# A change to a kernel

A Trainium2 kernel in raw Bass. Each change is traced through the code before it is run; then its result is given, and at the end why.

## The inputs

From the reference program:

~~~python
D_MODEL = 1024
BATCH = 1
SEQ = 512
DEPTH = 1
HEAD_DIM = 64
NA_HEADS = 8
NA_WIDTH = NA_HEADS * HEAD_DIM
NA_ROWS = 8
NA_COLS = 16
GRID_W = 64
DIL_PAIRS = ((128, 1), (512, 4), (2048, 16))
NB_GROUPS = len(DIL_PAIRS)
NB_HEADS_PER_GROUP = 4
NB_HEADS = NB_GROUPS * NB_HEADS_PER_GROUP
NB_WIDTH = NB_HEADS * HEAD_DIM
ALIBI_MAX_EXP = 8.0
LOCAL_QBLOCK = 64
D_FF = 2816
N_IN = 3 * NA_WIDTH + 3 * NB_WIDTH + 2 * D_MODEL
NORM_EPS = 1e-6
ATTN_SCALE = HEAD_DIM ** -0.5
DEPTH_2 = 2
CHUNK = 64
Q_BLOCK = 128
N_MIXERS = 4
GW = D_MODEL // N_MIXERS
HG = GW // HEAD_DIM
CG = GW // HG
DQ = HEAD_DIM // 2
RW_DECAY_RANK = 32
RW_A_RANK = 32
RW_GATE_RANK = 64
RW_GN_EPS = 64e-5
SG_CHUNK = 128
FFN_CONV = 3
ROPE_THETA = 10000.0
EPS = 1e-6
NEG_INF = -1e30
A_SIZES = [GW, GW, GW, RW_DECAY_RANK, RW_A_RANK, RW_GATE_RANK]
B_SIZES = [GW, GW, GW]
C_SIZES = [GW, GW]
D_SIZES = [GW, GW, GW, HG]
GROUP_COLS = [sum(A_SIZES), sum(B_SIZES), sum(C_SIZES), sum(D_SIZES)]
def setup_inputs(seed=0):
    out = dict(first_inputs(seed))
    for name, value in second_inputs(seed + 1).items():
        if name != "x":
            out[name + "_2"] = value
    return out
def setup_inputs(seed=0):
    import zlib
    import numpy as np
    out = dict(_drawn_inputs(seed))
    spreads = {}
    factors = {'ffn2_post_g': 3.532,
     'ada_b_2': 2.67,
     'norm1_g_2': 4.674,
     'norm2_g_2': 4.237,
     'rw_w0_2': 4.168,
     'rw_w_up_2': 4.879,
     'rw_a0_2': 8.0,
     'rw_k_k_2': 200.0,
     'rw_k_a_2': 8.0,
     'rw_ln_g_2': 64.0,
     'rw_ln_b_2': 200.0,
     'df_lam_q1_2': 43.882,
     'df_lam_k1_2': 42.815,
     'df_lam_q2_2': 8.0,
     'df_lam_k2_2': 64.0,
     'df_q_g_2': 8.0,
     'df_k_g_2': 8.0,
     'df_sub_g_2': 200.0,
     'sg_b_2': 23.163,
     'sg_ln_g_2': 35.69,
     'sg_ln_b_2': 64.0,
     'fx_q_g_2': 67.842,
     'fx_k_g_2': 65.933,
     'fx_f_b_2': 34.454,
     'ffn_conv_b_2': 22.806}
    for name, (base, spread) in spreads.items():
        noise = np.random.default_rng([zlib.crc32(name.encode()), seed]).standard_normal(out[name].shape)
        drawn = base * np.exp(spread * noise) if base else spread * noise
        out[name] = jnp.asarray(drawn.astype(out[name].dtype))
    for name, factor in factors.items():
        out[name] = (out[name] * factor).astype(out[name].dtype)
    return out
~~~

## The kernel

This version passes the check below. Parts that the changes do not touch are left out, as marked.

~~~python
from contextlib import ExitStack, contextmanager
import numpy as np
import concourse.bass as bass
from concourse import mybir
F32 = mybir.dt.float32
F32R = mybir.dt.float32r
ALU = mybir.AluOpType
ACT = mybir.ActivationFunctionType
AX = mybir.AxisListType
P = 128
T = 512
NT = T // P
D = 1024
KD = D // P
# ... lines 15 to 25 left out
class Counts:
# ... lines 27 to 40 left out
    def mark(self, sem, name):
        self.value[sem] = self.value.get(sem, PRIME) + 1
        self.names[self.scope + name] = (sem, self.value[sem])
        if self.stream:
            self.names[self.scope + self.of(self.stream, self.now, name)] = (sem, self.value[sem])
        return self.sems[sem], 1
    def done(self, name, back=0):
        if not self.known or back > self.now:
            return self.sems["pe"], PRIME
        full = self.scope + name
        if self.stream:
            turn = self.scope + self.of(self.stream, self.now - back, name)
            full = turn if turn in self.known else full
        sem, value = self.known[full if full in self.known else name]
        return self.sems[sem], value
    def mine(self, sem):
        return self.sems[sem], self.value.get(sem, PRIME)
# ... lines 58 to 60 left out
def by_time(x, n):
    return x[:, n * P:n * P + P]
# ... lines 63 to 81 left out
class Machine:
    def __init__(self, nc, ctx, m):
# ... lines 84 to 88 left out
        sem = lambda n: ctx.enter_context(nc.semaphore(n))
# ... lines 90 to 93 left out
        self.const_landed, self.mats_landed = sem("columns_landed"), sem("matrices_landed")
# ... lines 95 to 98 left out
        self.bank = [ctx.enter_context(nc.psum_tensor(f"bank{b}", [P, 512], F32)) for b in range(8)]
# ... lines 100 to 108 left out
        self.sq = self.alias("h_squares", [P, KD, T], F32, self.places["h_hi"])
# ... lines 110 to 143 left out
        for i in range(first, s.passes if after is None else after):
            self.m.turn(s.name, i)
            for j in range(s.body):
                one(i, j)
        self.m.turn("", 0)
    def act_hi(self, act, s, i, j, layer=0):
        slot = (s.first + j) % RAW
        act.wait_ge(self.landed[slot], s.turn(i, j, layer) * 16 + 16)
        act.wait_ge(self.chunk_done, s.number(i, j, layer) + (PRIME + 1 - HI))
        act.activation(self.whi[slot][:, :], self.raw[slot][:, :], ACT.Copy).then_inc(self.hi_made, 1)
    def pool_stream(self, pool, s, layer=0, part=None, head=0):
        def one(i, j):
            kt = s.chunks[j][3]
            slot, lo = (s.first + j) % RAW, (s.first + j) % LO
            pool.wait_ge(self.hi_made, s.number(i, j, layer) + (PRIME + 1))
            pool.wait_ge(self.chunk_done, s.number(i, j, layer) + (PRIME + 1 - LO))
            pool.tensor_tensor(self.wlo[lo][:, 0:kt * P], self.raw[slot][:, 0:kt * P],
                               self.whi[slot][:, 0:kt * P].bitcast(F32), ALU.subtract).then_inc(self.lo_made, 1)
        if part is not None:
            for j in part:
                one(0, j)
        else:
            for j in range(head, s.body):
                one(0, j)
            self.run(pool, s, one, 1)
    def chunk_ready(self, eng, s, i, j, layer=0):
        eng.wait_ge(self.chunk_done, s.number(i, j, layer) + (PRIME + 1))
    def pe_tile(self, pe, s, j, k, bank, hi, lo, first, last):
        wh, wl = self.whi[(s.first + j) % RAW], self.wlo[(s.first + j) % LO]
        b = slice(k * P, k * P + P)
        pe.matmul(bank[:, :], wh[:, b], hi[:, k, :], start=first, stop=False)
        pe.matmul(bank[:, :], wh[:, b], lo[:, k, :], start=False, stop=False)
        return pe.matmul(bank[:, :], wl[:, b], hi[:, k, :], start=False, stop=last)
    def pe_part(self, pe, s, j, bank, hi, lo, part, parts):
        at = [KD * n // parts for n in (part, part + 1)]
        if part == 0:
            pe.wait_ge(self.lo_made, s.number(0, j, 0) + (PRIME + 1))
        for k in range(*at):
            ins = self.pe_tile(pe, s, j, k, bank, hi, lo, k == 0, k == KD - 1)
        if part == parts - 1:
            ins.then_inc(self.chunk_done, 1)
    def pe_chunk(self, pe, s, i, j, bank, hi, lo, layer=0, first=True, last=True, tiles=None, order=None, amid=None):
        order = range(s.chunks[j][3]) if order is None else order
        pe.wait_ge(self.lo_made, s.number(i, j, layer) + (PRIME + 1))
        for n, k in enumerate(order):
            if amid is not None and n == len(order) // 2:
                amid()
            if tiles is not None:
                for name in [tiles(k)] if isinstance(tiles(k), str) else tiles(k):
                    pe.wait_ge(*self.m.done(name))
            ins = self.pe_tile(pe, s, j, k, bank, hi, lo, first and n == 0, last and n == len(order) - 1)
        ins.then_inc(self.chunk_done, 1)
    def pe_two(self, pe, s, banks, hi, lo, layer, tiles, lag=3):
        for k in range(KD + lag):
            if k < KD:
                if k == 0:
                    pe.wait_ge(self.lo_made, s.number(0, 0, layer) + (PRIME + 1))
                pe.wait_ge(*self.m.done(tiles(k)))
                ins = self.pe_tile(pe, s, 0, k, banks[0], hi, lo, k == 0, k == KD - 1)
                if k == KD - 1:
                    ins.then_inc(self.chunk_done, 1)
            if k >= lag:
                if k == lag:
                    pe.wait_ge(self.lo_made, s.number(0, 1, layer) + (PRIME + 1))
                ins = self.pe_tile(pe, s, 1, k - lag, banks[1], hi, lo, k == lag, k == KD + lag - 1)
        ins.then_inc(self.chunk_done, 1)
    def rms_act(self, act, nm, src, ready, sq=None, landed=None):
        m, sq = self.m, self.sq if sq is None else sq
        for k in range(KD):
            if ready is not None:
                act.wait_ge(*m.done(ready(k)))
            if landed is not None and k % 2 == 0:
                act.wait_ge(landed[k // 2], 16)
            if k == 0:
                act.activation(self.tmp[2][:, 0:1], self.eps, ACT.Sqrt).then_inc(*m.mark("act", f"{nm}.table"))
            act.activation(sq[:, k, :], src[:, k, :], ACT.Square).then_inc(*m.mark("act", f"{nm}.sq{k}"))
        act.wait_ge(*m.done(f"{nm}.sum{KD - 1}"))
        act.activation(self.tmp[2][:, 0:P], self.bank[7][:, 0:P], ACT.Sqrt, bias=self.eps, scale=1.0 / D).then_inc(*m.mark("act", f"{nm}.std"))
    def rms_pe(self, pe, nm, sq=None):
        m, sq = self.m, self.sq if sq is None else sq
# ... lines 224 to 232 stand in the diff
        if k == 0:
            pe.wait_ge(self.mats_landed, 16)
        for t in range(NT):
            x = pe.matmul(self.bank[7][32 * t:32 * t + 32, 0:P], self.ones[:, 0:32], by_time(sq[:, k, :], t),
                          start=k == 0, stop=k == KD - 1)
        x.then_inc(*m.mark("pe", f"{nm}.sum{k}"))
    def spread_pe(self, pe, nm):
        m = self.m
        pe.wait_ge(*m.done(f"{nm}.rows"))
        for t in range(NT):
            row = self.ident[:, 32 * t:32 * t + 1].to_broadcast([P, P])
            x = pe.matmul(by_time(self.bank[6], t), row, self.tmp[3][:, 0:P], start=True, stop=True)
        x.then_inc(*m.mark("pe", f"{nm}.rstd"))
    def rms_dve(self, dve, nm):
        m = self.m
        dve.wait_ge(*m.done(f"{nm}.std"))
        dve.reciprocal(self.tmp[3][:, 0:P], self.tmp[2][:, 0:P]).then_inc(*m.mark("dve", f"{nm}.rows"))
        dve.wait_ge(*m.done(f"{nm}.rstd"))
    def post_dve(self, dve, nm, gain, half, h=None, h_gain=None):
        m = self.m
        self.rms_dve(dve, nm)
        for k in range(KD + 1):
            if k < KD:
                t = self.tmp[4 + k % 4]
                dve.scalar_tensor_tensor(t[:, :], self.f[:, k, :], gain(k), self.bank[6][:, :], ALU.mult, ALU.mult).then_inc(*m.mark("dve", f"{nm}.t{k}"))
                dve.wait_ge(*m.done(f"{nm}.t{k}"))
                dve.scalar_tensor_tensor(self.x[:, k, :], t[:, :], half, self.x[:, k, :], ALU.mult, ALU.add).then_inc(*m.mark("dve", f"{nm}.x{k}"))
            if h is not None and k:
                self.bare_lo(dve, h, h_gain, k - 1)
        dve.wait_ge(*m.mine("dve"))
    def halve_dve(self, dve, nm, columns):
        dve.tensor_scalar(columns, columns, 0.5, None, ALU.mult).then_inc(*self.m.mark("dve", f"{nm}.halved"))
        dve.wait_ge(*self.m.done(f"{nm}.halved"))
    def shared_post_dve(self, dve, nm, gain, h=None, h_gain=None):
        m = self.m
        self.rms_dve(dve, nm)
        for k in range(KD + 2):
            if k < KD:
                t = self.tmp[4 + k % 4]
                if k >= 4 and k % 2:
                    dve.wait_ge(*m.done(f"{nm}.x{k - 4}"))
                dve.scalar_tensor_tensor(t[:, :], self.f[:, k, :], gain(k), self.bank[6][:, :], ALU.mult, ALU.mult).then_inc(*m.mark("dve", f"{nm}.t{k}"))
                if k % 2 == 0:
                    dve.wait_ge(*m.done(f"{nm}.t{k}"))
                    dve.tensor_tensor(self.x[:, k, :], t[:, :], self.x[:, k, :], ALU.add).then_inc(*m.mark("dve", f"{nm}.x{k}"))
            if h is not None and k >= 2:
                dve.wait_ge(*m.done(f"{nm}.x{k - 2}"))
                self.bare_lo(dve, h, h_gain, k - 2)
        dve.wait_ge(*m.mine("dve"))
        dve.wait_ge(*m.done(f"{nm}.x{KD - 1}"))
    def shared_post_pool(self, pool, nm):
        m = self.m
        for k in range(1, KD, 2):
            pool.wait_ge(*m.done(f"{nm}.t{k}"))
            pool.tensor_tensor(self.x[:, k, :], self.tmp[4 + k % 4][:, :], self.x[:, k, :], ALU.add).then_inc(*m.mark("pool", f"{nm}.x{k}"))
    def bare_lo(self, dve, nm, gain, k):
        dve.wait_ge(*self.m.done(f"{nm}.hh{k}"))
        dve.scalar_tensor_tensor(self.hl[:, k, :], self.x[:, k, :], gain(k), self.hh[:, k, :].bitcast(F32), ALU.mult, ALU.subtract).then_inc(*self.m.mark("dve", f"{nm}.h{k}"))
    def bare_act(self, act, nm, ready, gain, following, landed=None, weights=None):
        m = self.m
        for k in range(KD):
            if ready is not None:
                act.wait_ge(*m.done(ready(k)))
            if weights is not None and k == 0:
                self.act_hi(act, weights, 0, 0)
            if landed is not None and k % 2 == 0:
                act.wait_ge(landed[k // 2], 16)
            act.activation(self.hh[:, k, :], self.x[:, k, :], ACT.Copy, scale=gain(k)).then_inc(*m.mark("act", f"{nm}.hh{k}"))
            if weights is not None and k == 2:
                self.act_hi(act, weights, 0, 1)
        self.act_hi(act, following, 0, 2)
        self.first_squares_act(act, nm)
    def first_squares_act(self, act, nm):
        for k in range(KD):
            act.activation(self.first_squares[:, k, :], self.x[:, k, :], ACT.Square).then_inc(*self.m.mark("act", f"{nm}.sq{k}"))
    def turned_act(self, act, nm, ready, gain, following, source, target):
        m = self.m
        for k in range(KD):
            act.wait_ge(*m.done(ready(k)))
            act.activation(target(self.hh[:, k, :]), source(self.x[:, k, :]), ACT.Copy, scale=gain(k)).then_inc(*m.mark("act", f"{nm}.hh{k}"))
# ... lines 313 to 320 left out
    def bare_std_act(self, act, nm):
        m = self.m
        act.wait_ge(*m.done(f"{nm}.sum{KD - 1}"))
        act.activation(self.tmp[2][:, 0:P], self.bank[7][:, 0:P], ACT.Sqrt, bias=self.eps, scale=1.0 / D).then_inc(*m.mark("act", f"{nm}.std"))
    def bare_factor_dve(self, dve, nm, factor=None, source=lambda x: x, target=lambda x: x):
# ... lines 326 to 329 left out
    def token_factor_pe(self, pe, nm, factor):
        m = self.m
        pe.wait_ge(*m.done(f"{nm}.factor"))
        for c, order in enumerate((by_time, by_class)):
# ... lines 334 to 341 left out
    def pre_dve(self, dve, nm, gain, source=lambda x: x, target=lambda x: x):
# ... lines 343 to 352 left out
    def pre_act(self, act, nm, source=lambda x: x, target=lambda x: x):
# ... lines 354 to 377 left out
        self.pair, self.keys, self.at, self.wide, self.bank, self.bank_at = pair, keys, at, wide, bank, bank_at
# ... lines 379 to 382 left out
class PairAttention:
    def __init__(self, mc, nm, units, q, k, v, z, pt, turned, o_banks, evac, q_ready, v_ready, hi, lo, staged, table):
        self.mc, self.nm, self.units = mc, nm, units
# ... lines 386 to 395 left out
        mc, m, nm, units = self.mc, self.mc.m, self.nm, self.units
# ... lines 397 to 411 left out
        mc, m, nm, units = self.mc, self.mc.m, self.nm, self.units
# ... lines 413 to 457 left out
    def turn_out(self, eng, mine, n):
        mc, m, nm = self.mc, self.mc.m, self.nm
        for name, by, bank, dst, src, pars in self.evac:
            if by != mine:
# ... lines 462 to 467 left out
            if mine == "act":
# ... lines 469 to 472 left out
        mc, m, nm = self.mc, self.mc.m, self.nm
# ... lines 474 to 481 left out
        mc, m, nm = self.mc, self.mc.m, self.nm
# ... lines 483 to 498 left out
    def rows_dve(self, dve, n):
        mc, m, nm = self.mc, self.mc.m, self.nm
# ... lines 501 to 503 left out
        for par in range(2):
# ... lines 505 to 507 left out
            for k, (first, last, table, scale) in enumerate(u.sums):
# ... lines 509 to 513 left out
                dve.tensor_tensor_reduce(self.z[n % 3][:, par, p.at:p.at + w],
                                         mc.bank[p.bank[par]][:, p.bank_at:p.bank_at + w], table(par), scale[par], 3e38,
                                         ALU.add, ALU.min, low[:, c:c + 1]).then_inc(
                                             *m.mark("dve", f"{nm}.z{n}.{par}"))
            if len(u.sums) == 2:
                dve.wait_ge(*m.mine("dve"))
# ... lines 520 to 522 left out
        mc, m, nm = self.mc, self.mc.m, self.nm
# ... lines 524 to 531 left out
    def dve(self, dve, begun):
# ... lines 533 to 540 left out
        dve.wait_ge(*m.mine("dve"))
    def pool(self, pool):
        mc, m, nm = self.mc, self.mc.m, self.nm
# ... lines 544 to 556 left out
    def done(self):
        return [f"{self.nm}.lo{self.count - 1}", f"{self.nm}.hi{self.count - 1}"]
class Project:
    def __init__(self, mc, stream, hi, lo, ready, put, order=lambda j, x: x, scale=lambda j: 1.0, blocks=False, tiles=None, factor=None, norm=None, begun=0):
        self.tiles, self.factor, self.norm, self.begun = tiles, factor, norm, begun
        self.mc, self.s, self.hi, self.lo, self.ready, self.put = mc, stream, hi, lo, ready, put
# ... lines 563 to 588 left out
    def empty(self, eng, mine, layer):
        s, mc, m = self.s, self.mc, self.mc.m
        def one(i, j):
            if mine == "act":
                mc.act_hi(eng, s, i, j + AHEAD, layer)
            dst, by = self.put(i, j)
            if by != mine:
# ... lines 596 to 606 left out
            elif mine == "act":
# ... lines 608 to 617 left out
    def done(self):
        return [f"{self.s.name}.out{j}" for j in range(self.s.body)]
class ProjectTokens:
    def __init__(self, mc, stream, hi, lo, ready, v, groups, second=(), factor=None, between={}):
        self.factor, self.between = factor, between
        self.mc, self.s, self.hi, self.lo, self.ready, self.v, self.groups = mc, stream, hi, lo, ready, v, groups
        self.second = second
    def pe(self, pe, layer=0):
        s, mc, m = self.s, self.mc, self.mc.m
# ... lines 627 to 647 left out
    def empty(self, eng, mine, layer):
        s, mc, m = self.s, self.mc, self.mc.m
        for b0, j0, j1, wide, at, order in self.groups:
            for j in range(j0, j1):
                if mine == "act":
# ... lines 653 to 658 left out
            for n in range(NT):
# ... lines 660 to 664 left out
                if mine == "act" and n % 2 == 0:
                    eng.activation(dst, src, ACT.Copy, scale=factor).then_inc(*m.mark("act", f"{s.name}.out{b0 + n}"))
                elif mine == "dve" and n % 2:
# ... lines 668 to 672 left out
    def done(self):
        return [f"{self.s.name}.out{g[0] + n}" for g in self.groups for n in range(NT)]
class LayerProject(Project):
# ... lines 676 to 689 left out
        s, mc, m, b = self.s, self.mc, self.mc.m, self.block
# ... lines 691 to 699 left out
    def dve(self, dve, layer):
        s, mc, m, b = self.s, self.mc, self.mc.m, self.block
        for j in range(s.body):
            if j < 7:
                dve.wait_ge(*m.done(f"{s.name}.now{j}"))
                dve.scalar_tensor_tensor(b.pj[:, j, 1:T], mc.bank[j % 4][:, 0:T - 1], b.col("mu", j), b.pj[:, j, 1:T], ALU.mult, ALU.add).then_inc(*m.mark("dve", f"{s.name}.out{j}"))
# ... lines 706 to 709 left out
class LayerTokens:
    def __init__(self, mc, stream, ready, block):
        self.mc, self.s, self.ready, self.block = mc, stream, ready, block
    def pe(self, pe, layer):
        s, mc, m = self.s, self.mc, self.mc.m
        mc.need(pe, *self.ready)
        def product(out, j, n, i, per, wide, k):
            wh, wl = mc.whi[(s.first + j) % RAW], mc.wlo[(s.first + j) % LO]
            b = slice(i * wide, i * wide + wide)
            hi, lo = by_time(mc.hh[:, k, :], n), by_time(mc.hl[:, k, :], n)
# ... lines 720 to 739 left out
        s, mc, m, v = self.s, self.mc, self.mc.m, self.block.v3
# ... lines 741 to 752 left out
    def dve(self, dve, layer):
        s, mc, m, v = self.s, self.mc, self.mc.m, self.block.v3
# ... lines 755 to 764 left out
        dve.wait_ge(*m.mine("dve"))
# ... lines 766 to 769 left out
    def done(self):
        return [f"{self.s.name}.out{n}" for n in range(6)]
class Modulation:
    def __init__(self, mc, nm, first, ready, ada):
        self.mc, self.nm, self.first, self.ready, self.ada = mc, nm, first, ready, ada
        self.begun = False
    def sp(self, sp, i):
        mc, m = self.mc, self.mc.m
# ... lines 778 to 783 left out
    def dve(self, dve, i, j):
        mc, m = self.mc, self.mc.m
# ... lines 786 to 789 left out
        if j == 3:
            dve.wait_ge(*m.mine("dve"))
            dve.tensor_copy(mc.mod_all[:, i * 4 + self.first:i * 4 + self.first + 4], mc.ada_sum[:, :]).then_inc(
                *m.mark("dve", f"{self.nm}.put"))
            dve.wait_ge(*m.mine("dve"))
class FeedForward:
    def __init__(self, mc, nm, first, ready, ada=(None, None), norm=None):
        self.mc, self.nm, self.ready, self.norm = mc, nm, ready, norm
# ... lines 798 to 805 left out
        self.mc.sp_stream(sp, self.up, arrays, after=lambda i: self.ada_up.sp(sp, i) if i else None, each=begin)
# ... lines 807 to 812 left out
        self.mc.sp_stream(sp, self.down, arrays, after=rows, late=late)
# ... lines 814 to 817 left out
        mc, m, nm = self.mc, self.mc.m, self.nm
# ... lines 819 to 843 left out
        mc, m, nm = self.mc, self.mc.m, self.nm
# ... lines 845 to 863 left out
    def dve(self, dve):
        mc, m, nm = self.mc, self.mc.m, self.nm
# ... lines 866 to 894 left out
        dve.wait_ge(*m.mine("dve"))
class ConvFeedForward(FeedForward):
# ... lines 897 to 907 left out
        mc, m, nm = self.mc, self.mc.m, self.nm
# ... lines 909 to 928 left out
        mc, m, nm = self.mc, self.mc.m, self.nm
# ... lines 930 to 946 left out
    def dve(self, dve, layer):
        mc, m, nm = self.mc, self.mc.m, self.nm
        def up(i, j):
# ... lines 950 to 952 left out
            for back in (1, 2):
                dve.scalar_tensor_tensor(t[:, back:T], mc.bank[j][:, 0:T - back], self.column(f"tap{2 - back}", i * 4 + j), t[:, back:T], ALU.mult, ALU.add).then_inc(*m.mark("dve", f"{nm}.tap{2 - back}{j}"))
                dve.wait_ge(*m.mine("dve"))
# ... lines 956 to 962 left out
        def down(i, j):
            o, part = divmod(j, 3)
            if part == 2:
                mc.chunk_ready(dve, self.down, i, j, layer)
                xs = mc.x[:, i * 4 + o, :]
                dve.scalar_tensor_tensor(xs, mc.bank[o][:, :], self.gate(i * 4 + o), xs, ALU.mult, ALU.add).then_inc(*m.mark("dve", f"{nm}.f{o}"))
        mc.run(dve, self.down, down)
        dve.wait_ge(*m.mine("dve"))
# ... lines 971 to 975 left out
for _n, _w in LAYER_COLUMNS:
    LAYER_AT[_n] = sum(w for _, w in LAYER_COLUMNS[:len(LAYER_AT)])
LAYER_WIDTH = sum(w for _, w in LAYER_COLUMNS)
# ... lines 979 to 999 left out
class SecondBlock:
    def __init__(self, mc, ins, first, n_layer=2):
        self.mc, self.m, self.ins, self.n_layer = mc, mc.m, ins, n_layer
# ... lines 1003 to 1039 left out
        width = sum(w for _, w in SHARED)
# ... lines 1041 to 1067 left out
        m, mc, ins = self.m, self.mc, self.ins
# ... lines 1069 to 1075 left out
        m, mc, ins = self.m, self.mc, self.ins
# ... lines 1077 to 1096 left out
        m, mc = self.m, self.mc
# ... lines 1098 to 1105 left out
    def dve_all(self, dve):
        m, mc, col, pj = self.m, self.mc, self.col, self.pj
        tt, ts, stt = dve.tensor_tensor, dve.tensor_scalar, dve.scalar_tensor_tensor
        MU, AD, SU = ALU.mult, ALU.add, ALU.subtract
        for l in range(self.n_layer):
          with m.layer(l):
            dve.wait_ge(mc.layer_landed, l * 32 + 32)
            tt(self.mod[:, :], mc.mod_all[:, l * 48:l * 48 + 48], self.lc[:, LAYER_AT["ada_b"]:LAYER_AT["ada_b"] + 48], AD).then_inc(*m.mark("dve", "vector"))
            dve.wait_ge(*m.mine("dve"))
            for b in range(2):
# ... lines 1116 to 1118 left out
                dve.wait_ge(*m.mine("dve"))
                tt(self.gain[:, 8 * b:8 * b + 8], self.gain[:, 8 * b:8 * b + 8], self.lc[:, n:n + 8], MU).then_inc(*m.mark("dve", "vector"))
                dve.wait_ge(*m.mine("dve"))
            mc.shifted_dve(dve, "l1")
            dve.wait_ge(*m.mine("dve"))
# ... lines 1124 to 1126 left out
            dve.wait_ge(*m.mine("dve"))
            la = LAYER_AT["lam"]
            for c in range(2):
                tt(self.lc[:, la + 64 * c:la + 64 * c + 32], self.lc[:, la + 64 * c:la + 64 * c + 32], self.lc[:, la + 64 * c + 32:la + 64 * c + 64], MU).then_inc(*m.mark("dve", "vector"))
                dve.wait_ge(*m.mine("dve"))
                dve.tensor_reduce(self.lamc[:, c:c + 1], self.lc[:, la + 64 * c:la + 64 * c + 32], AX.X, AD).then_inc(*m.mark("dve", "df.dots"))
                dve.wait_ge(*m.mine("dve"))
# ... lines 1134 to 1142 left out
            dve.wait_ge(*m.mine("dve"))
# ... lines 1144 to 1153 left out
        self.N, self.NT, self.TM = hat("mat_N", two, 0), hat("mat_NT", two, 2), hat("mat_TM", two, 10)
# ... lines 1155 to 1165 left out
    def rw_prep_dve(self, dve, j, l):
        m, mc, col = self.m, self.mc, self.col
        tt, ts, stt = dve.tensor_tensor, dve.tensor_scalar, dve.scalar_tensor_tensor
        MU, AD, SU = ALU.mult, ALU.add, ALU.subtract
        own = lambda: dve.wait_ge(*m.mine("dve"))
# ... lines 1171 to 1241 left out
    def rw_prep_act(self, act, j):
        m, mc, col, pj = self.m, self.mc, self.col, self.pj
        both = range(2)
        if 8 <= j <= 15:
            act.wait_ge(*m.done(f"l.pa.out{j - 1}"))
            act.activation(self.squares[:, j - 8, :], self.pt_(j - 1), ACT.Square).then_inc(*m.mark("act", f"dfp.sq{j - 8}"))
# ... lines 1248 to 1265 left out
        elif j == 13:
            act.wait_ge(*m.done("dfp.sum"))
# ... lines 1268 to 1281 left out
        elif j == 17:
# ... lines 1283 to 1285 left out
            act.wait_ge(*m.mine("act"))
            act.activation(F, F, ACT.Exp, scale=-1.0).then_inc(*m.mark("act", "fx.exp"))
            act.wait_ge(*m.mine("act"))
            act.activation(F, F, ACT.Ln, bias=1.0).then_inc(*m.mark("act", "fx.ln"))
    def rw_prep_pe(self, pe, j, l):
        m, mc, pj, lo = self.m, self.mc, self.pj, self.lora
# ... lines 1292 to 1306 left out
        elif j == 12:
# ... lines 1308 to 1311 left out
            x.then_inc(*m.mark("pe", "dfp.sum"))
# ... lines 1313 to 1321 left out
    def v_prep_pe(self, pe, j):
        m, mc, pj, lo = self.m, self.mc, self.pj, self.lora
        mm = lambda out, a, b: pe.matmul(out, a, b, start=True, stop=True)
        if j == 0:
# ... lines 1326 to 1331 left out
            x.then_inc(*m.mark("pe", "fxp.sum"))
# ... lines 1333 to 1342 left out
    def v_prep_act(self, act, j):
        m, mc, pj = self.m, self.mc, self.pj
        if j == 0:
# ... lines 1346 to 1348 left out
            mc.need(act, "fxp.sum")
# ... lines 1350 to 1356 left out
    def v_prep_dve(self, dve, j):
        m, mc, col = self.m, self.mc, self.col
        tt, ts, stt = dve.tensor_tensor, dve.tensor_scalar, dve.scalar_tensor_tensor
        MU, AD, SU = ALU.mult, ALU.add, ALU.subtract
        own = lambda: dve.wait_ge(*m.mine("dve"))
# ... lines 1362 to 1423 left out
    def rw_pe(self, pe):
        m, mc = self.m, self.mc
# ... lines 1426 to 1428 left out
        bank = self.scan_bank
# ... lines 1430 to 1510 left out
        def variances():
            for i, k in enumerate((2, 3, 0, 1)):
                heads = self.sh["head_window"][:, 6 - 2 * i:38 - 2 * i]
                for q in range(NT):
                    x = mm(bank("var")[32 * q:32 * q + 32, 0:P], heads, by_time(mc.tmp[k], q), start=i == 0, stop=i == 3)
            x.then_inc(*m.mark("pe", "mx.var"))
        def spread(i):
            for q in range(NT):
                for par in range(2):
                    row = mc.ident[:, 32 * q + 2 * i + par:32 * q + 2 * i + par + 1].to_broadcast([P, HD])
                    x = mm(by_time(bank(f"x{i}")[halves[par], :], q), row, mc.tmp[6][:, 0:P])
# ... lines 1522 to 1532 left out
        need("l.pc.out3", "fxp.n2")
# ... lines 1534 to 1536 left out
        need("fxp.n3", "rw.N0.0")
# ... lines 1538 to 1720 left out
        need("fxp.n0", "fxp.n1", "fxp.n2", "fxp.n3", "mx.z7.0")
# ... lines 1722 to 1804 left out
        m, mc, pj, U = self.m, self.mc, self.pj, self.units
# ... lines 1806 to 2110 left out
    def rw_pool(self, pool):
        m, mc, pj, U = self.m, self.mc, self.pj, self.units
# ... lines 2113 to 2121 left out
        def gating(n):
            pool.tensor_tensor(v[:, n, :], v[:, n, :], self.sgrow[:, 0, :], ALU.mult).then_inc(*m.mark("pool", "sg.g"))
            pool.wait_ge(*m.mine("pool"))
            pool.tensor_tensor(v[:, n, :], v[:, n, :], self.sgrow[:, 1, :], ALU.add).then_inc(*m.mark("pool", "sg.v"))
# ... lines 2126 to 2135 left out
        pool.tensor_tensor(self.pick[0:8, :, :], one(0), one(4), ALU.add).then_inc(*m.mark("pool", "fx.pick"))
        pool.tensor_tensor(self.sgw[:, :, :], self.sgw[:, :, :], tri, ALU.mult).then_inc(*m.mark("pool", "sg.w"))
        need("rw.N1.0")
        pool.tensor_tensor(cut(self.TM, 1), cut(self.N, 1), mask("eye2"), ALU.add).then_inc(*m.mark("pool", "rw.IN1"))
        gating(3)
        need("rw.N0.0")
        pool.tensor_tensor(cut(self.TM, 0), cut(self.N, 0), mask("eye2"), ALU.add).then_inc(*m.mark("pool", "rw.IN0"))
# ... lines 2143 to 2221 left out
    def rw_dve(self, dve, l):
        m, mc, col, pj, U = self.m, self.mc, self.col, self.pj, self.units
        tt, ts, stt = dve.tensor_tensor, dve.tensor_scalar, dve.scalar_tensor_tensor
        MU, AD, SU = ALU.mult, ALU.add, ALU.subtract
        need = lambda *names: mc.need(dve, *names)
        own = lambda: dve.wait_ge(*m.mine("dve"))
# ... lines 2228 to 2568 left out
        m, mc, col, pj = self.m, self.mc, self.col, self.pj
# ... lines 2570 to 2586 left out
        m, mc, pj = self.m, self.mc, self.pj
# ... lines 2588 to 2606 left out
def build(nc, ins, out, known):
    m = Counts(known)
    with ExitStack() as ctx:
        mc = Machine(nc, ctx, m)
        ncol = ins["columns"].shape[1]
        mc.cols = mc.sbuf("columns", [P, ncol])
        nmat = ins["matrices"].shape[1]
        mc.mats = mc.sbuf("matrices", [P, nmat])
        mc.ident, mc.ones = mc.mats[:, 0:P], mc.mats[:, P:2 * P]
        mc.eps = mc.cols[:, ncol - 1:ncol]
        mc.negmax, mc.sums, mc.inv = (mc.sbuf(n, [P, 32]) for n in ("negmax", "sums", "inv"))
        mc.lows = mc.sbuf("lows", [P, 16])
        mc.mod_all = mc.sbuf("mod_all", [P, 96])
        mc.silu_c, mc.ada_sum = mc.sbuf("silu_c", [P, D]), mc.sbuf("ada_sum", [P, 4])
        mc.token_factor = mc.sbuf("token_factor", [P, 4 * NT])
        mc.layer_landed, mc.late_landed = (
            ctx.enter_context(nc.semaphore(n)) for n in ("layer_landed", "late_landed"))
        mc.ada_landed = [ctx.enter_context(nc.semaphore(f"ada_landed{k}")) for k in range(2)]
        mc.ada = [mc.alias(f"ada{k}", [P, D], F32, mc.places[f"tmp{4 + 2 * k}"]) for k in range(2)]
# ... lines 2626 to 2631 left out
        mc.ah = at("hidden_hi", [P, KF, T], F32R, 0)
        mc.first_squares = at("first_squares", [P, KD, T], F32, 30)
        mc.factor = second.F if second is not None else mc.sbuf("factor", [P, T])
        mc.al = at("hidden_lo", [P, KF, T], F32R, KF)
# ... lines 2636 to 2650 left out
        ada = [Modulation(mc, n, f, ready, ins["ada"]) for n, f, ready in (
            ("ada1.", -4, "n1.h7"), ("ada2.", up - 4, "ada1.3"), ("ada3.", up, "ada2.3"),
            ("ada4.", up + 4, "n3.h7"), ("ada5.", 2 * up + 4, "ada4.3"))]
        ff1 = FeedForward(mc, "ff1", 0, "n1.h", (ada[0], (ada[1], ada[2])), "n1")
# ... lines 2655 to 2660 left out
        ff2 = FeedForward(mc, "ff2", w_out.end, "n3.h", (ada[3], (ada[4],)), "n3")
# ... lines 2662 to 2664 left out
        pa_kq = Project(mc, a_kq, mc.hh, mc.hl, [],
                        lambda i, j: ((qa if j // 4 else ka)[:, j % 4, :], "dve"),
                        scale=lambda j: HD ** -0.5 if j // 4 else 1.0, tiles=lambda k: f"n2.h{k}", factor=mix_factor, norm="n2")
        pa_v = ProjectTokens(mc, a_v, mc.hh, mc.hl, ["n2.token_factor"] * NT, va, [(4, 0, 4, 512, 0, by_time)], factor="n2",
# ... lines 2669 to 2679 left out
        def near_out(n, bank):
            p, t = divmod(n, NT)
            return by_time(oah[:, p, :], t), bank[:, 0:P]
        a_att = PairAttention(mc, "aatt", near, qa, ka, va, z_a, pt_a, lambda par, i: (4 + par, i * P), [6, 7],
                              [("pt0.", "act", 4, lambda w: pt_a[:, 0, 0:w], lambda b, w: b[:, 0:w], (0,)),
                               ("pt1.", "dve", 5, lambda w: pt_a[:, 1, 0:w], lambda b, w: b[:, 0:w], (1,))],
                              pa_kq.done(), (pa_v.done()[:2], pa_v.done()[2:]), near_out, lambda n: by_time(oal[:, n // NT, :], n % NT),
# ... lines 2687 to 2694 left out
        pb_v = ProjectTokens(mc, b_v, mc.hh, mc.hl, pb_kq.done()[8:], vb,
                             [(0, 0, 4, 512, 0, by_class), (4, 4, 6, 256, 512, by_time)], factor="n2",
# ... lines 2697 to 2742 left out
        def dve_second(dve):
            if second is None:
                return
            dve.wait_ge(*m.mine("dve"))
            second.dve_all(dve)
        def sp_first(sp, x_part):
            def begin(j):
                if j == 0:
                    x_part(0)
                    x_part(1)
                if j == 1:
                    x_part(2)
                    sp.dma_start(mc.mats[:, :], ins["matrices"]).then_inc(mc.mats_landed, 16)
                    x_part(3)
                if j == 2:
                    sp.dma_start(mc.silu_c[:, :], ins["c"]).then_inc(mc.c_landed, 16)
            ff1.sp(sp, ins, begin)
            mc.sp_stream(sp, a_kq, ins)
            sp.wait_ge(*m.done("ff1.alo1"))
            sp.wait_ge(mc.chunk_done, PRIME + ff1.end)
            mc.sp_stream(sp, a_v, ins, each=lambda j: sp.dma_start(
                table_a[:, 2 * j:2 * j + 2, :], ins["table_a"][:, 2 * j:2 * j + 2, :]).then_inc(mc.table_landed[0], 16))
            def dilated_tables(j):
                if j == 3:
                    for x in a_att.done():
                        sp.wait_ge(*m.done(x))
                    sp.dma_start(table_b[:, :, :], ins["table_b"]).then_inc(mc.table_landed[1], 16)
                    sp.dma_start(table_c[:, :, :], ins["table_c"]).then_inc(mc.table_landed[1], 16)
            mc.sp_stream(sp, b_kq, ins, each=dilated_tables)
            mc.sp_stream(sp, b_v, ins)
            mc.sp_stream(sp, gates, ins)
            mc.sp_stream(sp, w_out, ins)
            if second is not None:
                second.sp_columns(sp, 0)
            ff2.sp(sp, ins)
        def pool_first(pool):
            ff1.pool(pool)
            mc.pool_stream(pool, a_kq, part=range(AHEAD))
            mc.turned_pool(pool, "n2")
            mc.pool_stream(pool, a_kq, head=AHEAD)
            mc.pool_stream(pool, a_v)
            mc.pool_stream(pool, b_kq, part=range(2))
            a_att.pool(pool)
            mc.pool_stream(pool, b_kq, head=2)
            mc.pool_stream(pool, b_v)
            mc.pool_stream(pool, gates, part=range(2))
            b_att.pool(pool)
            mc.pool_stream(pool, gates, head=2)
            mc.pool_stream(pool, w_out)
            mc.pool_stream(pool, ff2.up, part=range(AHEAD))
            mc.shared_post_pool(pool, "p2")
            mc.pool_stream(pool, ff2.up, head=AHEAD)
            mc.pool_stream(pool, ff2.down)
            mc.pool_stream(pool, second.s_a, 0, range(AHEAD))
            mc.shared_post_pool(pool, "p4")
        def act_first(act):
            mc.bare_act(act, "n1", None, lambda k: col("ffn1_pre_g", k), ff1.up, mc.x_landed, ff1.up)
            def activate_c():
                act.wait_ge(mc.c_landed, 16)
                act.activation(mc.silu_c[:, :], mc.silu_c[:, :], ACT.Silu).then_inc(*m.mark("act", "ada.c"))
            ff1.act(act, activate_c)
            mc.rms_act(act, "p1", mc.f, lambda k: m.of("ff1.down", k // 4, f"ff1.f{k % 4}"))
            mc.turned_act(act, "n2", lambda k: f"p1.x{k}", lambda k: col("mix_pre_g", k), a_kq, grid_order, block_order)
            mc.act_hi(act, a_kq, 0, 3)
            mc.bare_std_act(act, "n2")
            for j in range(2, a_kq.body):
                mc.act_hi(act, a_kq, 0, j + AHEAD)
            pa_v.act(act)
            a_att.act(act, 3)
            pb_kq.act(act)
            pb_v.act(act)
            b_att.act(act, 2)
            def gate(i, j):
                mc.act_hi(act, gates, i, j + AHEAD)
                if j < 2:
                    act.wait_ge(*m.done(f"gate.f{j}"))
                    act.activation(mc.tmp[j][:, :], mc.tmp[j][:, :], ACT.Sigmoid).then_inc(*m.mark("act", f"gate.s{j}"))
                if j == 3:
                    act.wait_ge(*m.done("gate.sum"))
                    act.activation(mh[:, i, :], mc.tmp[4][:, :], ACT.Copy).then_inc(*m.mark("act", "gate.hi"))
            mc.run(act, gates, gate)
            pw_out.act(act)
            mc.rms_act(act, "p2", mc.f, lambda k: f"wo.out{k}")
            mc.bare_act(act, "n3", lambda k: f"p2.x{k}", lambda k: col("ffn2_pre_g", k), ff2.up)
            ff2.act(act)
            mc.rms_act(act, "p4", mc.f, lambda k: m.of("ff2.down", k // 4, f"ff2.f{k % 4}"))
# ... lines 2829 to 2836 stand in the diff
            a_att.dve(dve, 3)
            pb_kq.dve(dve)
            pb_v.dve(dve)
            b_att.dve(dve, 2)
            def gate(i, j):
                if j < 2:
                    mc.chunk_ready(dve, gates, i, j)
                    dve.tensor_tensor(mc.tmp[j][:, :], mc.bank[j][:, :], mix_factor[:, :], ALU.mult).then_inc(*m.mark("dve", f"gate.f{j}"))
                if j >= 2:
                    mc.chunk_ready(dve, gates, i, j)
                    dve.wait_ge(*m.done(f"gate.s{j - 2}"))
                    dve.wait_ge(*m.done("gate.lo", back=1))
                    dve.tensor_tensor(mc.tmp[j][:, :], mc.tmp[j - 2][:, :], mc.bank[j][:, :], ALU.mult).then_inc(*m.mark("dve", f"gate.m{j - 2}"))
                if j == 3:
                    dve.wait_ge(*m.mine("dve"))
                    dve.tensor_tensor(mc.tmp[4][:, :], mc.tmp[2][:, :], mc.tmp[3][:, :], ALU.add).then_inc(*m.mark("dve", "gate.sum"))
                    dve.wait_ge(*m.done("gate.hi"))
                    dve.tensor_tensor(ml[:, i, :], mc.tmp[4][:, :], mh[:, i, :].bitcast(F32), ALU.subtract).then_inc(*m.mark("dve", "gate.lo"))
# ... lines 2855 to 2860 stand in the diff
        def pe_first(pe):
            ff1.pe(pe)
            mc.rms_pe(pe, "p1")
            pa_kq.pe(pe)
            pa_v.pe(pe)
            a_att.pe(pe, 4, lambda pe, part: mc.pe_part(pe, b_kq, 0, mc.bank[0], mc.hh, mc.hl, part, 3))
            pb_kq.pe(pe)
            pb_v.pe(pe)
            b_att.pe(pe, 3, lambda pe, part: mc.pe_part(pe, gates, 0, mc.bank[0], mc.hh, mc.hl, part, 3))
            def gate(i, j):
                if i == j == 0:
                    return
                if j == 3:
                    for x in b_att.done():
                        pe.wait_ge(*m.done(x))
                pe.wait_ge(*m.done(f"gate.f{j}" if j < 2 else f"gate.m{j - 2}", back=1))
                hi, lo = ((mc.hh, mc.hl), (mc.hh, mc.hl), (oah, oal), (obh, obl))[j]
                mc.pe_chunk(pe, gates, i, j, mc.bank[j], hi, lo)
            mc.run(pe, gates, gate)
            def product(i, j):
                if j == 0:
                    pe.wait_ge(*m.done(m.of(gates.name, gates.passes - 2, "gate.lo")))
                if j >= 4:
                    pe.wait_ge(*m.done(f"wo.out{j - 4}"))
                mc.pe_chunk(pe, w_out, i, j, mc.bank[j % 4], mh, ml, tiles=None if j else lambda k: ["gate.lo"] if k == KD - 1 else [])
            mc.run(pe, w_out, product)
            mc.rms_pe(pe, "p2")
            ff2.pe(pe)
            mc.rms_pe(pe, "p4")
        block = ctx.enter_context(nc.Block())
        @block.sync
        def _(sp):
            xt = ins["x"].rearrange("(k p) t -> p k t", p=P)
            sp.dma_start(mc.cols[:, :], ins["columns"]).then_inc(mc.const_landed, 16)
            def x_part(q):
                sp.dma_start(mc.x[:, 2 * q:2 * q + 2, :], xt[:, 2 * q:2 * q + 2, :]).then_inc(mc.x_landed[q], 16)
            if 1 in PARTS:
                sp_first(sp, x_part)
            sp_second(sp)
            for k in range(KD):
                sp.wait_ge(*m.done("L1." + m.of("l.ff.down", k // 4, f"l.ff.f{k % 4}") if second else f"p4.x{k}"))
                sp.dma_start(out[k * P:k * P + P, :], mc.x[:, k, :]).then_inc(mc.stored, 16)
            sp.wait_ge(mc.stored, 16 * KD)
        @block.gpsimd
        def _(pool):
            pool.sem_inc(mc.sems["pool"], PRIME)
            pool.sem_inc(mc.lo_made, PRIME)
            if 1 in PARTS:
                pool_first(pool)
            pool_second(pool)
        @block.scalar
        def _(act):
            act.sem_inc(mc.sems["act"], PRIME)
            act.sem_inc(mc.hi_made, PRIME)
            act.wait_ge(mc.const_landed, 16)
            if 1 in PARTS:
                act_first(act)
            act_second(act)
        @block.vector
        def _(dve):
            dve.sem_inc(mc.sems["dve"], PRIME)
            dve.wait_ge(mc.const_landed, 16)
            if 1 in PARTS:
                dve_first(dve)
            dve_second(dve)
        @block.tensor
        def _(pe):
            pe.sem_inc(mc.sems["pe"], PRIME)
            pe.sem_inc(mc.chunk_done, PRIME)
            if 1 in PARTS:
                pe_first(pe)
            pe_second(pe)
    return m
def toeplitz_index():
    return np.arange(BT)[None, :] - np.arange(P)[:, None] - (NT - 1) * P
def table_near(rpb):
    p, c = np.arange(P)[:, None], np.arange(BT)[None, :]
    row = (c // 64) - (p // 64) - 6
    cq, ck = p % 64, c % 64
    col0 = np.clip(cq - 8, 0, 48)
# ... lines 2941 to 3051 left out
def layout(a):
# ... lines 3053 to 3090 left out
    d["matrices"] = np.concatenate([np.eye(P, dtype=np.float32), np.ones((P, P), np.float32), h[0], h[1],
# ... lines 3092 to 3108 left out
~~~

## The check

Each version is built for the chip and then run in the instruction-level simulator with its race detector on. The run must end, and the outputs must be finite and agree with the reference within bounds. A version can fail by a data race, a semaphore race, a deadlock, NaN or inf, wrong values, a read of memory that it has not written, or a refusal by the build. The simulator fills memory that was never written with NaN and refuses most reads of bytes that still belong to an earlier tile.

## Change 1, to the kernel above

~~~diff
--- before.py
+++ after.py
@@ -224,9 +224,21 @@
         for k in range(KD):
             self.square_sum_pe(pe, nm, sq, k)
         self.spread_pe(pe, nm)
+    def first_sums_dve(self, dve, nm):
+        m, total = self.m, self.first_squares[:, 0, :]
+        dve.wait_ge(*m.done(f"{nm}.sq0"))
+        for k in range(1, KD):
+            dve.wait_ge(*m.done(f"{nm}.sq{k}"))
+            dve.tensor_tensor(total, total, self.first_squares[:, k, :], ALU.add).then_inc(*m.mark("dve", f"{nm}.total"))
+            dve.wait_ge(*m.done(f"{nm}.total"))
     def first_sums_pe(self, pe, nm):
-        for k in range(KD):
-            self.square_sum_pe(pe, nm, self.first_squares, k)
+        m = self.m
+        pe.wait_ge(*m.done(f"{nm}.total"))
+        pe.wait_ge(self.mats_landed, 16)
+        for t in range(NT):
+            x = pe.matmul(self.bank[7][32 * t:32 * t + 32, 0:P], self.ones[:, 0:32], by_time(self.first_squares[:, 0, :], t),
+                          start=True, stop=True)
+        x.then_inc(*m.mark("pe", f"{nm}.sum{KD - 1}"))
     def square_sum_pe(self, pe, nm, sq, k):
         m = self.m
         pe.wait_ge(*m.done(f"{nm}.sq{k}"))
@@ -2829,8 +2841,10 @@
         def dve_first(dve):
             for k in range(KD):
                 mc.bare_lo(dve, "n1", lambda k: col("ffn1_pre_g", k), k)
+            mc.first_sums_dve(dve, "n1")
             ff1.dve(dve)
             mc.post_dve(dve, "p1", lambda k: col("ffn1_post_g", k), 0.5)
+            mc.first_sums_dve(dve, "n2")
             mc.bare_factor_dve(dve, "n2", mix_factor, grid_order, block_order)
             pa_kq.dve(dve)
             pa_v.dve(dve)
@@ -2855,6 +2869,7 @@
             mc.run(dve, gates, gate)
             pw_out.dve(dve)
             mc.shared_post_dve(dve, "p2", lambda k: col("mix_post_g", k), "n3", lambda k: col("ffn2_pre_g", k))
+            mc.first_sums_dve(dve, "n3")
             ff2.dve(dve)
             mc.halve_dve(dve, "p4", mc.cols[:, ins["where"]["ffn2_post_g"]:ins["where"]["ffn2_post_g"] + KD])
             mc.shared_post_dve(dve, "p4", lambda k: col("ffn2_post_g", k))
~~~

### Trace

1. The diff, in order.
 - Hunk 1a adds `first_sums_dve`: seven DVE adds per norm into `first_squares[:, 0, :]`, a [128, 512] fp32 slice. They read slices 1 to 7 and mark `{nm}.total` on semaphore `dve`.
 - Hunk 1b rewrites `first_sums_pe`: it waits for `{nm}.total` and `mats_landed`, issues four matmuls into bank 7 (32-partition strips, columns 0:128), and makes one mark, `{nm}.sum7`, on `pe`.
 - Hunk 2 calls `first_sums_dve` for "n1" before `ff1.dve`, and for "n2" between `post_dve` and `bare_factor_dve`.
 - Hunk 3 calls it for "n3" before `ff2.dve`.

2. Operands of the new adds. `total` and `self.first_squares[:, k, :]` are both SBUF, F32, 128 partitions starting at partition 0, with 512 elements. Both inputs start in one quadrant, so the quadrant hazard that the Trainium skill's VectorE page describes is absent. The output is identical to the first input, element for element, so there is no partial overlap. The operands are legal.

3. Who writes the squares? `first_squares_act` issues `act.activation(self.first_squares[:, k, :], self.x[:, k, :], ACT.Square)` and marks `{nm}.sq{k}` for k = 0 to 7. The DVE waits for `sq0` before the loop and for `sq{k}` in trip k. Trip 1 therefore follows the writes of slices 0 and 1, and trip 7 follows the write of slice 7. For "n2" the names come from `turned_act` or the left-out lines after it. The old PE code waited for `{nm}.sq{k}` through `square_sum_pe`, so those names are expected under "n2" too.

4. Does ACT reach the n1 squares? In `bare_act` they come after the eight `hh` copies and `self.act_hi(act, following, 0, 2)`. The `act_hi` call needs landed weights and a `chunk_done` value. The DVE's `bare_lo` trips for "n1" are all issued before `first_sums_dve`, so the PE has its `n1.h{k}` tiles. No cycle through the DVE appears on the printed lines.

5. The mark and wait in the loop need actual values. The line is `.then_inc(*m.mark("dve", f"{nm}.total"))`, followed by `dve.wait_ge(*m.done(f"{nm}.total"))`. The name carries no k. Question: which of the seven values does `done` return?

6. `mark` does `self.value[sem] = self.value.get(sem, PRIME) + 1` and then `self.names[self.scope + name] = (sem, self.value[sem])`. This is a plain assignment, so each new mark of a name replaces the last. `done` does not read `self.names`. It reads `self.known`: `sem, value = self.known[full if full in self.known else name]`.

7. Is `known` the same table, updated while it is traced? `build(nc, ins, out, known)` receives it and makes `Counts(known)`, and `done` has the branch `if not self.known ...: return self.sems["pe"], PRIME` for a trace made without it. The block order is sync, gpsimd, scalar, vector, tensor. The scalar code calls `m.done(f"{nm}.sum{KD - 1}")`, whose mark is made only later, in the tensor code. A table filled during this same trace could not supply that value. So `known` is the finished table of an earlier trace, and holds the last value of every repeated name.

8. Values for "n1". Let V be the `dve` count after the eight `bare_lo` marks `n1.h0` to `n1.h7`. With no earlier DVE marks in the printed path, V = PRIME + 8. The seven totals get V+1, V+2, ..., V+7. The table maps `n1.total` to V+7 = PRIME + 15.
 - Trip k=1: the add raises `dve` to V+1, and the wait asks for V+7.
 - Trip k=4 would have raised it to V+4, with the same wait for V+7.
 - Trip k=7 would be the first whose wait is met by its own add.

9. Can anything else raise `dve` from V+1 to V+7? The semaphore `dve` is marked by DVE instructions, and the initial `dve.sem_inc(mc.sems["dve"], PRIME)` is already counted in V. The six remaining increments sit behind the wait, on the same engine's stream. The wait blocks that stream, so the DVE waits for its own later instructions.

10. Could the turn mechanism pick a nearer value? `if self.stream:` adds a turn-qualified name, but `first_sums_dve` is called outside `mc.run`, and `run` ends with `self.m.turn("", 0)`. Even inside a turn, all seven trips would share a turn and a name. The suspicion stands.

11. How do repeated names elsewhere behave? In `dve_all` the marks `"vector"` and `"df.dots"` are repeated, but the waits after them are `dve.wait_ge(*m.mine("dve"))`, which returns the running count `self.value`. In `post_dve` the `done` waits use `{nm}.t{k}`, distinct for each k. Neither form resolves to a future mark, which the new loop does. The difference is real.

12. The PE side. `pe.wait_ge(*m.done(f"{nm}.total"))` with the last value V+7 is exactly what the PE needs: all seven adds finished. The four matmuls write partitions 32t to 32t+31 of bank 7 with `start=True, stop=True`. Each clears only its own quadrant, by the Trainium skill's PSUM page, so the strips do not disturb each other. `by_time(..., t)` gives 128 columns for t = 0 to 3. `sum7` is marked on the last matmul, and TensorE completes matmuls in order. The arithmetic is the same sum, folded over k first.

13. Names removed: `{nm}.sum0` to `{nm}.sum6` for the three first-sum norms. The printed consumer `bare_std_act` asks only for `sum{KD - 1}`. Consumers inside `FeedForward.pe` and `Project.pe` are left out, so nothing is concluded there.

14. Slice reuse. `first_squares` begins at place 30 of the region that holds `hidden_hi` and `hidden_lo`. The new adds are before `ff1.dve` in the DVE stream, and the PE's read is ahead of `sum7`, on which `std` depends. The left-out lines hold the hidden writes. The DVE does not get far enough for this to matter.

15. Consequence at n1. The DVE stops after its first add. The PE's `first_sums_pe` never sees `n1.total`, `n1.sum7` is never marked, and `bare_std_act`, if it is reached, never proceeds. `ff1.dve` never starts, so p1 and the output stores never occur. The same construction recurs for n2 and n3.

16. Weighing. The self-wait at k=1 of "n1" depends on no schedule. Before it, the new accesses are only the add of slices 0 and 1, ordered by `sq0` and `sq1`, so no race comes earlier on the printed lines. The forecast is a hang: the DVE waits for `dve` >= V+7 while holding it at V+1.

Verdict before the run: it deadlocks (chance of passing: 3 in 100).

### Result

The version deadlocked.

~~~text
DeadlockException: Deadlock detected!
simulate(): machine quiescent with 6 timeline(s) still parked — deadlock:
  Core 0: DVE waits for an instruction of its own.
  Core 0: DVE is stuck at I-6317 (EventSemaphore, just before kernel.py:232): dve_done (Sem102) is 73 and must be >= 79. DVE I-6318 (TensorTensor, kernel.py:232) would add 1, but comes 1 instruction after this wait, on the same engine; 1534 more instructions would add to it.
  Core 0: ACT is stuck at I-2854 (Activation, kernel.py:336): pe_done (Sem100) is 64 and must be >= 65. PE I-9730 (Matmult, kernel.py:239) would add 1, but comes 4 instructions after I-9726, where PE is stuck; 567 more instructions would add to it.
  Core 0: PE is stuck at I-9726 (EventSemaphore, just before kernel.py:239): dve_done (Sem102) is 73 and must be >= 79. DVE I-6318 (TensorTensor, kernel.py:232) would add 1, but comes 1 instruction after I-6317, where DVE is stuck; 1534 more instructions would add to it.
  Core 0: SP is stuck at I-212 (DMACopy, kernel.py:794): dve_done (Sem102) is 73 and must be >= 88. DVE I-6318 (TensorTensor, kernel.py:232) would add 1, but comes 1 instruction after I-6317, where DVE is stuck; 1534 more instructions would add to it.
  Core 0: PL is stuck at I-1293 (EventSemaphore, just before kernel.py:160): weight_hi_made (Sem108) is 68 and must be >= 69. ACT I-2857 (Activation, kernel.py:153) would add 1, but comes 2 instructions after I-2854, where ACT is stuck; 403 more instructions would add to it.
~~~

## Trying a fix

Steps 8 and 9 found it: with PRIME at 64, `dve_done` stands at V+1 = 73 and the DVE wants V+7 = 79, its own last `n1.total`. The in-loop wait must ask for the running count, as `m.mine("dve")` does; the PE's wait for the last total stays right.

~~~diff
--- before.py
+++ after.py
@@ -231,5 +231,5 @@
             dve.wait_ge(*m.done(f"{nm}.sq{k}"))
             dve.tensor_tensor(total, total, self.first_squares[:, k, :], ALU.add).then_inc(*m.mark("dve", f"{nm}.total"))
-            dve.wait_ge(*m.done(f"{nm}.total"))
+            dve.wait_ge(*m.mine("dve"))
     def first_sums_pe(self, pe, nm):
         m = self.m
~~~

Each trip now waits for the count that its own add reaches, 73 to 79 for n1, so the chain stays ordered and ends. The PE still waits for the seventh add. The one method serves n1, n2 and n3. No mark is added, so the counts do not move. The remaining risk is a hidden fault at n2 or n3, where left-out lines make the squares or reuse their region; it looks small. Chance of passing: 86 in 100.

The patched version passed the check.

The pass confirms that the running count closes the DVE's self-wait, and that n1, n2 and n3 then run through in the simulator; the patched version was not run on a chip. The patch cures the fault and gives up nothing of the change: each add still follows the last. "must ask for the running count" is too strong: a name for each k, with the PE waiting for the seventh, would also give every trip its own value.

## Why change 1 failed

A name marked several times with no turn to tell the marks apart stands in `known` with its last value alone, so on every trip of the marking loop but the last `done` points ahead of the trip. The rule comes from `mark` and `done`. Before the change the sums carried one name per k. The DVE's printed wait for its own repeated `gate.lo` stands in a stream, where `back=1` picks the mark of the turn before. A chip would hang too (not run): the later increments stand behind the wait.

The trace in hindsight. Steps 6 to 9 decided it and hold; the message gives PRIME as 64, as "PRIME + 15" requires. Step 7 inferred how `known` is filled from the printed order of the blocks, and the awaited value bears it out.

Steps 3, 13 and 14 rested partly on left-out lines: the n2 square names, the consumers of `sum0` to `sum6`, and the reuse of the region. The failing run stops before it settles them all; the pass of the patched version settles them for the simulator only. Step 15's doubt whether `bare_std_act` is reached is closed: counted through the diff, kernel.py:336 is its `Sqrt` activation, and ACT is stuck there, waiting for the first PE mark.

To carry over. When a loop marks one name several times and waits inside the same loop, check whether the wait resolves to the running count or to the name's last recorded value. The last value suits a consumer that needs every trip done, but deadlocks a producer that waits for it on any trip before the last.
